# A change to a kernel

A Trainium2 kernel in raw Bass. Each change is traced through the code before it is run; then its result is given, and at the end why.

## The inputs

From the reference program:

~~~python
D_MODEL = 1024
BATCH = 1
SEQ = 256
DEPTH = 4
DEC_BATCH = 1
DEC_SEQ = 1024
PAST_LEN = 512
GRID_W = 64
N_MIXERS = 3
N_A = (DEPTH + 2) // 3
N_B = (DEPTH + 1) // 3
N_C = DEPTH // 3
BRANCH = D_MODEL
HEAD_DIM = 64
N_HEADS = BRANCH // HEAD_DIM
KV_HEADS = 4
GROUPS = N_HEADS // KV_HEADS
MLA_Q_LORA = 384
MLA_KV_LORA = 256
MLA_NOPE = 64
MLA_ROPE = 32
MLA_V = HEAD_DIM
WINDOW = 128
Q_BLOCK = 128
ROPE_THETA = 10000.0
EPS = 1e-6
NEG_INF = -1e30
MLA_IN = MLA_Q_LORA + MLA_KV_LORA + MLA_ROPE + BRANCH
GQA_IN = N_HEADS * HEAD_DIM + 2 * KV_HEADS * HEAD_DIM + BRANCH
kernel_name = "hybrid_diffusion_prefix_mla_gqa_swa_step"
F32 = jnp.float32
_drawn_inputs = setup_inputs
def setup_inputs(seed: int = 0) -> dict:
    key = jax.random.key(seed)
    ks = jax.random.split(key, 26)
    nrm = jax.random.normal
    D = D_MODEL
    return {
        "x_prompt": nrm(ks[0], (BATCH, SEQ, D), F32),
        "x_sample": nrm(ks[1], (DEC_BATCH, DEC_SEQ, D), F32),
        "cache_mla_ckv": nrm(ks[2], (DEC_BATCH, N_A, PAST_LEN, MLA_KV_LORA), F32),
        "cache_mla_kpe": nrm(ks[3], (DEC_BATCH, N_A, PAST_LEN, MLA_ROPE), F32),
        "cache_gqa_k": nrm(ks[4], (DEC_BATCH, N_B, PAST_LEN, KV_HEADS, HEAD_DIM), F32),
        "cache_gqa_v": nrm(ks[5], (DEC_BATCH, N_B, PAST_LEN, KV_HEADS, HEAD_DIM), F32),
        "cache_swa_k": nrm(ks[6], (DEC_BATCH, N_C, PAST_LEN, KV_HEADS, HEAD_DIM), F32),
        "cache_swa_v": nrm(ks[7], (DEC_BATCH, N_C, PAST_LEN, KV_HEADS, HEAD_DIM), F32),
        "c": nrm(ks[8], (DEC_BATCH, D), F32),
        "c_ctx": nrm(ks[9], (D,), F32),
        "norm_g": 1.0 + 0.1 * nrm(ks[10], (DEPTH, D), F32),
        "w_ada": 0.5 * D ** -0.5 * nrm(ks[11], (DEPTH, D, 3 * D), F32),
        "b_ada": 0.01 * nrm(ks[12], (DEPTH, 3 * D), F32),
        "w_out": BRANCH ** -0.5 * nrm(ks[13], (DEPTH, BRANCH, D), F32),
        "mla_w_in": D ** -0.5 * nrm(ks[14], (N_A, D, MLA_IN), F32),
        "mla_q_norm": 1.0 + 0.1 * nrm(ks[15], (N_A, MLA_Q_LORA), F32),
        "mla_w_uq": MLA_Q_LORA ** -0.5 * nrm(ks[16], (N_A, MLA_Q_LORA, N_HEADS * (MLA_NOPE + MLA_ROPE)), F32),
        "mla_kv_norm": 1.0 + 0.1 * nrm(ks[17], (N_A, MLA_KV_LORA), F32),
        "mla_w_ukv": MLA_KV_LORA ** -0.5 * nrm(ks[18], (N_A, MLA_KV_LORA, N_HEADS * (MLA_NOPE + MLA_V)), F32),
        "gqa_w_in": D ** -0.5 * nrm(ks[19], (N_B, D, GQA_IN), F32),
        "gqa_q_norm": 1.0 + 0.1 * nrm(ks[20], (N_B, HEAD_DIM), F32),
        "gqa_k_norm": 1.0 + 0.1 * nrm(ks[21], (N_B, HEAD_DIM), F32),
        "swa_w_in": D ** -0.5 * nrm(ks[22], (N_C, D, GQA_IN), F32),
        "swa_sink": nrm(ks[23], (N_C, N_HEADS), F32),
        "final_norm_g": 1.0 + 0.1 * nrm(ks[24], (D,), F32),
    }
def setup_inputs(seed=0):
    import zlib
    import numpy as np
    out = dict(_drawn_inputs(seed))
    spreads = {}
    factors = {'cache_mla_ckv': 8.0,
     'cache_mla_kpe': 8.0,
     'cache_gqa_k': 8.0,
     'cache_gqa_v': 8.0,
     'cache_swa_k': 6.772,
     'cache_swa_v': 5.69,
     'b_ada': 4.088,
     'mla_q_norm': 8.0,
     'gqa_q_norm': 8.0,
     'swa_sink': 8.0}
    for name, (base, spread) in spreads.items():
        noise = np.random.default_rng([zlib.crc32(name.encode()), seed]).standard_normal(out[name].shape)
        drawn = base * np.exp(spread * noise) if base else spread * noise
        out[name] = __import__('jax').numpy.asarray(drawn.astype(out[name].dtype))
    for name, factor in factors.items():
        out[name] = (out[name] * factor).astype(out[name].dtype)
    return out
~~~

## The kernel

This version passes the check below. Parts that the changes do not touch are left out, as marked.

~~~python
from contextlib import ExitStack
import numpy as np
import concourse.bass as bass
from concourse import mybir
ALU = mybir.AluOpType
ACT = mybir.ActivationFunctionType
AX = mybir.AxisListType
F32 = mybir.dt.float32
F16 = mybir.dt.float16
P = 128
BANK = 512
D = 1024
KD = D // P
LAT, CTX, PAST = 1024, 256, 512
TOK = LAT + CTX
KEYS = PAST + TOK
NKT = KEYS // P
HEADS, KVH, HD = 16, 4, 64
QLORA, KVLORA, ROPE = 384, 256, 32
MLA_QK = HD + ROPE
# ... lines 21 to 24 left out
MAX_UNIT = 16.0
# ... lines 26 to 33 left out
        self.base = 0
    def done(self, n):
        self.base += n
def above_zero(value):
    return not isinstance(value, int) or value > 0
def peeled(eng, n, body):
    body(0, True, n == 1)
    if n > 3:
        with eng.Fori(1, n - 1) as i:
            body(i, False, False)
    else:
        for i in range(1, n - 1):
            body(i, False, False)
    if n > 1:
        body(n - 1, False, True)
def at(i, n=1):
    return slice(i, i + n) if isinstance(i, int) else bass.ds(i, n)
class Program:
    def __init__(self, nc, I, O):
        self.nc, self.I, self.O = nc, I, O
# ... lines 54 to 56 left out
        sb = lambda name, shape, dt: self.top.enter_context(nc.sbuf_tensor(name, shape, dt))
# ... lines 58 to 65 left out
        self.par = sb("params", [P, DEPTH * KD + KD + DEPTH * 24 + 2 * 3 + 2 * 2 + 4 + 16], F32)
        self.sc = sb("silu_c", [P, KD, 2], F32)
        self.ada = sb("ada", [P, 2, 24, 2], F32)
# ... lines 69 to 88 left out
        sb = lambda name, shape, dt: stack.enter_context(self.nc.sbuf_tensor(f"{name}_{n}", shape, dt))
# ... lines 90 to 127 left out
    def start(self, nxt, CK, cache):
        nc, I, S = self.nc, self.I, self.sem
        stack, sb, bank = self.phase()
# ... lines 131 to 134 left out
        s_row, s_ev = S("ada_row"), S("ada_row_taken")
# ... lines 136 to 144 left out
        own = sb("ada_w", [P, 2, 3, KD, P], F32)
# ... lines 146 to 165 left out
        NC = len(TOK_CHUNKS)
        parts = [(c, k) for c in range(NC) for k in range(KD)]
# ... lines 168 to 172 left out
        with nc.Block() as block:
# ... lines 174 to 195 left out
            def _(act):
# ... lines 197 to 218 left out
                for n in range(NC * KD):
                    k, cols, made, gain, shift = place(n)
# ... lines 221 to 282 left out
            def _(dve):
# ... lines 284 to 304 left out
                def product(n):
                    k, cols, made, gain, shift = place(n)
# ... lines 307 to 309 left out
                def low(n):
                    k, cols, made, gain, shift = place(n)
# ... lines 312 to 381 left out
    def out_norm(self, layer, nxt=(), kind=None, CK=None, cache=None):
        nc, I, S = self.nc, self.I, self.sem
        final = kind is None
        stack, sb, bank = self.phase()
# ... lines 386 to 398 left out
        s_whi, s_wlo, s_z, s_ev = S("w_hi"), S("w_lo"), S("z_ready"), S("z_taken")
# ... lines 400 to 405 left out
        NC = len(TOK_CHUNKS)
        done, bank_of, last_in = (0, KD), [], {}
# ... lines 408 to 690 left out
    def project(self, T, KT, weights, rhs, chunks, ring_n, groups, slots, nxt, v_weights=None, begun=False):
        nc = self.nc
        N = chunks[-1][0] + chunks[-1][1]
        stack, sb, bank = self.phase()
        S = self.sem
# ... lines 696 to 726 left out
        s_whi, s_wlo, s_z, s_ev = S("w_hi"), S("w_lo"), S("z_ready"), S("z_taken")
# ... lines 728 to 745 left out
        turn = 0
        for g in groups:
            g["last"] = g["tiles"][-1]
            for t in g["tiles"]:
                owner[t] = g
            if "gate" in g:
                slot = g["last"] % ring_n
# ... lines 753 to 759 left out
            turn = g["s3"] = max(turn, g["s2b"] + (1 if nrm or rope else 0))
# ... lines 761 to 766 left out
                cum["add"] += len(g["tiles"]) - 1
# ... lines 768 to 1007 left out
        s_zn.done(sum(1 for g in posts if g.get("norm") and g.get("rope")))
# ... lines 1009 to 1016 left out
    def values(self, KT, W, lhs, first_kt, cache, new_v, kind, Q, K, pro=None):
        nc = self.nc
        stack, sb, bank = self.phase()
        S = self.sem
# ... lines 1021 to 1042 left out
        with nc.Block() as block:
# ... lines 1044 to 1064 left out
            def _(act):
# ... lines 1066 to 1072 left out
                for n in range(made):
                    kt = first_kt + n
# ... lines 1075 to 1088 left out
            def _(dve):
# ... lines 1090 to 1096 left out
                for n in range(made):
                    kt = first_kt + n
# ... lines 1099 to 1135 left out
    def middle(self, layer_n, CQ, CK, Q, K, pro):
        nc, I = self.nc, self.I
        stack, sb, bank = self.phase()
        S = self.sem
        ROPES, NOPES, KEYT = 4, 8, 8
        SLOTS, DEPTH_W, LANDING, BATCH = 5, 4, 4, 5
        uq, uk, uv = I["mla_uq"][layer_n], I["mla_uk"][layer_n], I["mla_uv"][layer_n]
        QK_, KK_ = QLORA // P, KVLORA // P
# ... lines 1144 to 1160 left out
        units = [(t, kind, j, c0, n) for t, (kind, j) in enumerate(tiles) for c0, n in columns_of[kind]]
# ... lines 1162 to 1173 left out
        for w, t in enumerate(weighted):
            kind, j = tiles[t]
            src = {"rope": uq[j % 12], "nope": uq[(4 + j) % 12], "key": uk[j]}[kind]
            nk = KK_ if kind == "key" else QK_
            after = done_with[weighted[w - DEPTH_W]] if w >= DEPTH_W else 0
            turn = weighted[w - DEPTH_W] + 1 if w >= DEPTH_W else -1
# ... lines 1180 to 1215 left out
        s_whi, s_wlo, s_z, s_ev = S("w_hi"), S("w_lo"), S("z_ready"), S("z_taken")
# ... lines 1217 to 1248 left out
        with nc.Block() as block:
            @block.sync
            def _(sp):
                def load(n):
                    if above_zero(n - LANDING + 1):
                        sp.wait_ge(s_wlo.h, s_wlo.base + n - LANDING + 1)
                    _, _, src, _, nk, _, _ = pieces[n]
# ... lines 1256 to 1292 left out
            def _(act):
                pro["act_first"](act)
                def split_hi(n):
                    _, _, _, dst, nk, after, _ = pieces[n]
# ... lines 1297 to 1301 left out
                for t in range(-1, NT):
# ... lines 1303 to 1309 left out
                    for u in of_tile[t]:
# ... lines 1311 to 1324 left out
                        elif kind == "value":
                            act.activation(staged[batch_of(j) % 2][:, :, 0, j % BATCH], src.rearrange("p (h d) -> p h d", d=HD),
                                           ACT.Copy, scale=1.0 / W_SCALE).then_inc(s_hi.h, 1)
# ... lines 1328 to 1341 left out
            def _(dve):
                pro["dve_first"](dve)
                def split_lo(n):
                    _, _, _, dst, nk, after, _ = pieces[n]
# ... lines 1346 to 1350 left out
                for t in range(-1, NT):
# ... lines 1352 to 1356 left out
                    for u in of_tile[t]:
# ... lines 1358 to 1362 left out
                        if kind == "value":
                            out = staged[batch_of(j) % 2][:, :, :, j % BATCH]
                            dve.scalar_tensor_tensor(out[:, :, 1], src.rearrange("p (h d) -> p h d", d=HD), 1.0 / W_SCALE,
                                                     out[:, :, 0], ALU.mult, ALU.subtract).then_inc(s_lo.h, 1)
# ... lines 1367 to 1379 left out
                    if t in turns_cos:
# ... lines 1381 to 1383 left out
                        dve.wait_ge(s_ev.h, s_ev.base + evicted[done_with[2 * g + 1]])
                        dve.tensor_tensor(ob[:, 0], z[:, 2 * g], self.cos[:], ALU.mult)
                        dve.tensor_tensor(ob[:, 1], z[:, 2 * g + 1], self.cos[:], ALU.mult).then_inc(s_d.h, 1)
                    if t in turns_sin:
# ... lines 1388 to 1391 left out
                        dve.tensor_tensor(y, z[:, 2 * g], self.sin[:], ALU.mult).then_inc(s_d.h, 1)
                    if t in turns_sum:
# ... lines 1394 to 1396 left out
                        dve.tensor_tensor(ob[:, 1], ob[:, 1], y, ALU.add).then_inc(s_st2.h, 1)
# ... lines 1398 to 1400 left out
            def _(pool):
                self.wait_gates(pool)
                pool.memset(K[MLA_QK:MLA_QK + 1, :, 1, :], MAX_UNIT).then_inc(s_row.h, 1)
# ... lines 1404 to 1407 left out
            def _(pe):
                for u, (t, kind, j, c0, n) in enumerate(units):
# ... lines 1410 to 1415 left out
                    if u >= 3:
                        if units[u - 3][1] == "rope":
                            pe.wait_ge(s_ev.h, s_ev.base + evicted[u - 2])
                        else:
                            pe.wait_ge(s_lo.h, s_lo.base + split[u - 2])
                    for h0 in range(0, n, BANK):
                        hn = min(BANK, n - h0)
                        cols = slice(c0 + h0, c0 + h0 + hn)
# ... lines 1424 to 1448 left out
    def wait_gates(self, eng):
        for sem, stored in self.gates_out:
            eng.wait_ge(sem.h, stored)
# ... lines 1452 to 1459 left out
        for dst, src in moves:
# ... lines 1461 to 1464 left out
        for dst, src in ((Q[:, h % 3, 0], q), (Q[0:HD, h % 3, 1], q[0:HD])):
# ... lines 1466 to 1469 left out
        for dst, src in ((K[0:HD, kv % 2, 0], k[0:HD]), (K[HD:P, kv % 2, 0], k[0:HD]), (K[0:HD, kv % 2, 1], k[HD:P])):
            sp.dma_start(dst, src).then_inc(s_lk.h, 16)
    def attention(self, kind, Q, K, ada_layer, nxt, make_values, v_home=None, o_home=None):
        nc = self.nc
        S = self.sem
        stack, sb, bank = self.phase()
        mla, swa = kind == 0, kind == 2
        scale = (MLA_QK if mla else HD) ** -0.5
        mrow = MLA_QK if mla else HD
        wide = 3 * P + KD * 32
        VC = 2 * HD + 1
        if v_home is None:
            V = sb("v_lo_hi_one", [P, 2, NKT, VC + 1], F16)
# ... lines 1483 to 1489 stand in the diff
            rows = self.cos[:, 0:3 * P]
            sc32 = self.cos[:, 3 * P:3 * P + KD * 32].rearrange("p (k m) -> p k m", k=KD)
            A = self.ada[:, ada_layer % 2]
            ada_bias = self.par[:, self.off_b + 24 * ada_layer:self.off_b + 24 * (ada_layer + 1)]
        if swa:
            sink = self.par[:, self.par.shape[1] - 16:]
            es32 = sb("exp_sink", [P, 3, 3, 4], F32)
            sink_raw = sb("sink_raw", [P, HEADS], F32)
# ... lines 1498 to 1501 left out
        units = [(0, 512), (512, 512), (LAT, CTX)]
# ... lines 1503 to 1525 left out
        NS = len(steps)
        last_of = {u: max(j for j, s in enumerate(steps) if s[0] == u) for u in range(3)}
        def maxima_of(u):
            q0, nq = units[u]
            found = []
            for t in range(nq // P):
                if u == 2:
                    found.append(("max", u, t, 0, PAST + LAT, CTX, []))
                elif not swa:
                    found += [("max", u, t, c, c * 512, 512, []) for c in range(3)]
                else:
                    i = q0 // P + t
                    lo, hi = max(i - 1, 0), min(i + 1, LAT // P - 1)
                    masks = ([(0, 1)] if lo == i - 1 else []) + ([((hi - lo) * P, 0)] if hi == i + 1 else [])
                    found += [("max", u, t, 0, 0, PAST, []), ("max", u, t, 1, PAST + lo * P, (hi - lo + 1) * P, masks)]
            return found
        first_of = {u: min(j for j, s in enumerate(steps) if s[0] == u) for u in range(3)}
# ... lines 1543 to 1560 stand in the diff
                made = [(0, e) for e in own[j]] + [(1, e) for e in ahead[j]]
                if j in out_step[b]:
                    made.append((0, ("out", out_step[b][j])))
# ... lines 1564 to 1570 stand in the diff
        ring = [(b, n) for b in range(2) for n in range(len(stream[b]))]
        ring += [None] * (-len(ring) % R)
        place = {bn: n for n, bn in enumerate(ring) if bn}
        before_all = [e for step in ahead for e in step]
# ... lines 1575 to 1577 left out
        def items(b, j, last):
            if last and b == 1:
                return [n for n in at_step[b][j] if stream[b][n][0] == 0 and stream[b][n][1][0] != "out"]
            return at_step[b][j]
        def entry_bank(i, b, n):
            if isinstance(i, int) and i < 0:
                return MB[sum(d for d, e in stream[b][:n]) % 2]
# ... lines 1585 to 1593 stand in the diff
                return so_far(p + P2, on_pool) - so_far(P2 - 1, on_pool)
            return sum(((q % NS) in pooled) == on_pool for q in range(p + 1))
        def wait_lo(eng, i, p):
            on_pool = (p % P2) % NS in pooled
            s = s_pp if on_pool else s_pl
            eng.wait_ge(s.h, s.base + i * so_far(P2 - 1, on_pool) + so_far(p, on_pool))
# ... lines 1600 to 1603 left out
        s_row, s_sc, s_p32, s_ph, s_pl, s_av = (S("ones_beside_v"), S("scores"), S("p_f32"), S("p_hi"), S("p_lo"), S("pv"))
        s_me, s_red, s_m4, s_neg, s_mr = S("max_entry"), S("max_part"), S("max_row"), S("neg_max"), S("m_in_q")
        s_ev, s_den, s_rd, s_on = S("o_taken"), S("den_sink"), S("rden"), S("o_normed")
        s_tr, s_og, s_oh, s_ol = S("o_turned"), S("o_gated"), S("o_hi"), S("o_lo")
        s_es, s_raw = S("exp_sink"), S("sink_raw")
# ... lines 1609 to 1617 left out
        def wait_head(pe, pair, b):
            h = pair * 2 + b
            if mla:
                pe.wait_ge(s_ld[b].h, s_ld[b].base + pair * 64 + 96)
            else:
# ... lines 1623 to 1633 stand in the diff
            sp.dma_start(V[:, b, :, 0:HD], src[:, 1]).then_inc(s_lv[b].h, 16)
        def load_ada(sp, group, b):
            if ada:
                src = self.I["w_ada"][at(group + ada_layer * KD), :, :, b * (KD // 2):(b + 1) * (KD // 2)]
                sp.dma_start(aw[:, b], src.rearrange("a p r k m -> (a p) r k m")).then_inc(s_la[b].h, 16)
        def load_gate(sp, tile):
            sp.dma_start(G[:], self.GS[at(tile)].rearrange("a p n -> (a p) n")).then_inc(s_lg.h, 16)
# ... lines 1641 to 1653 left out
        def take_ada(dve, mb, group):
            out = A[:, at(group * 3, 3), :]
            dve.tensor_tensor(out, mb[:, 0:6].rearrange("p (r c) -> p r c", r=3),
                              ada_bias[:, at(group * 3, 3)].unsqueeze(2).to_broadcast([P, 3, 2]), ALU.add
                              ).then_inc(s_at.h, 1)
# ... lines 1659 to 1666 stand in the diff
                m -= R
# ... lines 1668 to 1674 stand in the diff
                    return
        def wait_taken(pe, i, b, n):
            e = stream[b][n][1]
            if e[0] == "out":
                u = e[1]
                pair = i if u == 0 else i - 1
                if not above_zero(pair + 1):
                    return False
                pe.wait_ge(s_og.h, s_og.base + pair * 3 + u + 1)
# ... lines 1684 to 1690 stand in the diff
            elif hb == 1:
                pe.wait_ge(s_ar.h, s_ar.base + pair + 1)
            elif above_zero(pair):
                pe.wait_ge(s_at.h, s_at.base + pair)
            else:
                return False
            return True
# ... lines 1698 to 1703 left out
        def gate_out(dve, mb, pair, u):
# ... lines 1705 to 1709 left out
            dve.tensor_tensor(og[:, q0:q0 + nq], mb[:, 0:nq], G[:, q0:q0 + nq], ALU.mult).then_inc(s_og.h, 1)
# ... lines 1711 to 1718 left out
        def emit_entry(pe, i, b, n):
            mb = entry_bank(i, b, n)
# ... lines 1721 to 1728 left out
            hd, k = pair * 2 + hb, order.index(e)
# ... lines 1730 to 1732 left out
            if e[0] == "max":
                _, u, t, c, k0, nk, masks = e
# ... lines 1735 to 1755 left out
            else:
                u = e[1]
                r = mb.bitcast(F16)
                pe.wait_ge(s_neg.h, s_neg.base + hd * 3 + nturn[k] + 1)
# ... lines 1760 to 1763 left out
        def take_entry(dve, i, b, n):
            e = stream[b][n][1]
            if e[0] == "out":
                pair = i if e[1] == 0 else i - 1
                if above_zero(pair + 1):
                    gate_out(dve, entry_bank(i, b, n), pair, e[1])
                return
            pair, hb = head_of(i, b, n)
            hd, k = pair * 2 + hb, order.index(e)
            if e[0] == "ada" and hb == 0 and above_zero(pair):
                dve.wait_ge(s_me.h, s_me.base + hd * NE + k + 1)
                take_ada(dve, entry_bank(i, b, n), pair - 1)
            if e[0] == "ada" and hb == 1:
                if above_zero(pair):
                    dve.wait_ge(s_at.h, s_at.base + pair)
                dve.wait_ge(s_me.h, s_me.base + hd * NE + k + 1)
                dve.tensor_copy(rows, entry_bank(i, b, n)[:, 0:3 * P]).then_inc(s_ar.h, 1)
            if e[0] != "max":
                return
            _, u, t, c, k0, nk, masks = e
            o = turn_order[u]
            par = (3 * hb + o) % 2
            dve.wait_ge(s_me.h, s_me.base + hd * NE + k + 1)
# ... lines 1787 to 1805 stand in the diff
                return
            pair, hb = head_of(i, b, n)
            hd, k = pair * 2 + hb, order.index(e)
            u = e[1]
            q0, nq = units[u]
            o, nt = turn_order[u], nq // P
            r = entry_bank(i, b, n).bitcast(F16)
            act.wait_ge(s_me.h, s_me.base + hd * NE + k + 1)
            act.activation(Q[mrow:mrow + 1, q_slot(hd, hb), 0 if mla else 1, q0:q0 + nq], r[0:1, 0:nq], ACT.Copy
                           ).then_inc(s_mr.h, 1)
            if swa:
                act.wait_ge(s_neg.h, s_neg.base + hd * 3 + o + 1)
                if above_zero(hd - 2):
                    act.wait_ge(s_rd.h, s_rd.base + (hd - 3) * 3 + u + 1)
                act.activation(es32[:, hd % 3, u, 0:nt], negm[:, (3 * hb + o) % 2, 0:nt], ACT.Exp, scale=scale * MAX_UNIT,
                               bias=sink[:, at(hd)]).then_inc(s_es.h, 1)
        def values_first(pool):
            pool.memset(negm[:], 0.0).then_inc(s_nz.h, 1)
            pool.memset(V[:, :, :, 2 * HD:], 1.0).then_inc(s_row.h, 1)
        def maxima_first(dve):
            if swa:
                self.wait_gates(dve)
                dve.tensor_scalar(sink_raw[:], sink, 1.0 / scale, None, ALU.mult).then_inc(s_raw.h, 1)
# ... lines 1829 to 1831 left out
        before = [n for n, (d, e) in enumerate(stream[1]) if d == 1]
# ... lines 1833 to 1839 left out
        halves = [slice(0, KD // 2), slice(KD // 2, KD)]
        landing = [sb(f"next_w_f32_{n}", [P, KD // 2, P], F32)[:] for n in range(2 if swa else 1)]
        if not swa:
# ... lines 1843 to 1849 stand in the diff
        rd = sb("recip_den", [P, 2, 4], F32)
        if o_home is None:
            o_n = sb("o_normed", [P, TOK // P, P], F32)
# ... lines 1853 to 1858 left out
        with nc.Block() as block:
            @block.sync
            def _(sp):
# ... lines 1862 to 1864 left out
                def body(i, first, last):
                    for j in range(2):
                        if last and j == 1:
                            continue
                        h = i * 2 + j
                        kv = (i + j) // 2
                        if above_zero(h * NS):
                            sp.wait_ge(s_sc.h, s_sc.base + h * NS)
                        if mla:
                            if not (first and j == 0):
                                self.load_qk(sp, Q, K, h + 1, 1 - j)
                        else:
                            if h + 2 < HEADS:
                                self.load_q(sp, Q, h + 2)
                            if h % 4 == 1 and h + 3 < HEADS:
                                self.load_k(sp, K, h // 4 + 1)
                        if above_zero(h * NS):
                            sp.wait_ge(s_av.h, s_av.base + h * NS)
                        load_v(sp, h + 1, kv, 1 - j)
                        load_ada(sp, i + j, 1 - j)
                        if j == 0 and not first:
                            sp.wait_ge(s_og.h, s_og.base + i * 3)
                            load_gate(sp, i)
                pairs_of_heads(sp, body)
                for b in range(3):
                    if not mla:
                        sp.wait_ge(s_lq[b].h, s_lq[b].base + 32 * len(range(b, HEADS, 3)))
                for b in range(2):
                    if mla:
                        sp.wait_ge(s_ld[b].h, s_ld[b].base + 64 * NB + 32)
                    else:
                        sp.wait_ge(s_lk[b].h, s_lk[b].base + 48 * (KVH // 2))
                    sp.wait_ge(s_lv[b].h, s_lv[b].base + 32 * NB)
                    if ada:
                        sp.wait_ge(s_la[b].h, s_la[b].base + 16 * NB)
                sp.wait_ge(s_lg.h, s_lg.base + 16 * NB)
            @block.tensor
            def _(pe):
                def pv(i, p):
                    q = p % P2
                    b = q // NS
                    u, blocks, cols = steps[q % NS]
                    g = i * P2 + p
                    un = 3 * b + u - (6 if p < 0 else 0)
                    wait_lo(pe, i, p)
                    first = q % NS == first_of[u]
                    if not above_zero(g):
                        pe.wait_ge(s_row.h, s_row.base + 1)
                    if first and u == 0:
                        pe.wait_ge(s_lv[b].h, s_lv[b].base + i * 32 + 32)
                    if first and above_zero(i * 6 + un):
                        pe.wait_ge(s_ev.h, s_ev.base + i * 6 + un)
                    fresh = first
                    for kt, q0, nq, off, _ in blocks:
                        for j in range(nq // P):
# ... lines 1920 to 1935 stand in the diff
                            g = i * P2 + p
                            todo = items(b, p % NS, last)
                            if p % NS == first_of[u]:
                                pe.wait_ge(s_mr.h, s_mr.base + (i * 2 + b) * 3 + turn_order[u] + 1)
                            if above_zero(g - 1):
                                pe.wait_ge(s_ph.h, s_ph.base + g - 1)
                            for n, (kt, q0, nq, off, masks) in enumerate(blocks):
                                dst = SB[p % 2][:, off // BANK, off % BANK:off % BANK + nq]
                                ops = pairs(i * 2 + b, b, slice(kt * P, (kt + 1) * P), slice(q0, q0 + nq))
                                for m, (lhs, rhs) in enumerate(ops):
                                    scored = pe.matmul(dst, lhs, rhs, start=(m == 0),
                                                       stop=(m == len(ops) - 1),
                                                       skip_group_check=swa)
                                for m, (mo, which) in enumerate(masks):
                                    scored = pe.matmul(SB[p % 2][:, mo // BANK, mo % BANK:mo % BANK + P], negi,
                                                       mask_below if which else mask_above, start=False,
                                                       stop=True, skip_group_check=True)
                                if n == 0:
                                    for k in todo[:1]:
                                        emit_entry(pe, i, b, k)
# ... lines 1956 to 1968 stand in the diff
                                turn_out(pe, MB[0], NB - 1, 0)
                pairs_of_heads(pe, body)
                if ada:
# ... lines 1972 to 1974 left out
                pe.wait_ge(s_ph.h, s_ph.base + HEADS * NS)
                for u in range(2):
                    q0, nq = units[u]
                    if u == 1:
                        pe.wait_ge(s_og.h, s_og.base + 3 * NB - 2)
# ... lines 1980 to 1986 left out
                            pe.matmul(bank[0][:, u], self.w0[:, 0, a, k], self.H[:, h, k, q0:q0 + nq],
                                      start=(k == 0 and m == 0), stop=(k == KD - 1 and m == 2))
            @block.scalar
# ... lines 1990 to 2031 stand in the diff
                    u = steps[q % NS][0]
                    if q % NS != last_of[u]:
                        return
                    un = 3 * (q // NS) + u - (6 if e < 0 else 0)
                    b = q // NS
                    nt = units[u][1] // P
# ... lines 2038 to 2065 stand in the diff
                        if last and NS <= p < P2 and out_step[1].get(p % NS) == 0:
                            gate_out(dve, MB[0], NB - 1, 0)
                    if first:
                        self.next_lo(dve, nx)
                pairs_of_heads(dve, body)
                if ada:
                    dve.wait_ge(s_me.h, s_me.base + HEADS * NE + 1)
                    take_ada(dve, MB[1], KD - 1)
                    dve.wait_ge(s_at.h, s_at.base + KD)
                    dve.scalar_tensor_tensor(A[:, KD:2 * KD, :], A[:, KD:2 * KD, :], 1.0,
                                             self.norm_g(ada_layer).unsqueeze(2).to_broadcast([P, KD, 2]),
                                             ALU.add, ALU.mult).then_inc(s_fin.h, 1)
# ... lines 2078 to 2080 left out
            def _(pool):
# ... lines 2082 to 2086 left out
                def norm(i, un):
                    b, u = (un // 3) % 2, un % 3
                    q0, nq = units[u]
                    nt, n = nq // P, i * 6 + un
                    pool.wait_ge(s_ev.h, s_ev.base + n + 1)
                    pool.wait_ge(s_rd.h, s_rd.base + n + 1)
                    if b == 0 and above_zero(i):
                        pool.wait_ge(s_tr.h, s_tr.base + i * 3 + u - 2)
# ... lines 2095 to 2124 stand in the diff
        for b in range(2):
            if mla:
                s_ld[b].done(64 * NB + 32)
# ... lines 2128 to 2131 left out
        for b in range(3):
            if not mla:
                s_lq[b].done(32 * len(range(b, HEADS, 3)))
        G_ = HEADS * NS
        for s in (s_sc, s_p32, s_ph, s_av):
            s.done(G_)
# ... lines 2138 to 2144 stand in the diff
            s.done(3 * NB)
        s_ol.done(3 * NB + 3)
        if swa:
            for s in (s_es, s_den):
                s.done(3 * HEADS)
# ... lines 2150 to 2156 left out
def build(nc, I, O):
# ... lines 2158 to 2161 left out
    for layer, kind in enumerate(KINDS):
        n = seen[kind]
        seen[kind] += 1
        own = ExitStack()
        def head_slots():
            return (own.enter_context(nc.sbuf_tensor(f"q_slots_{layer}", [P, 2 if kind == 0 else 3, 2, TOK], F16)),
                    own.enter_context(nc.sbuf_tensor(f"k_slots_{layer}", [P, 2, 2, KEYS], F16)))
# ... lines 2169 to 2261 left out
def kernel(**inputs):
# ... lines 2263 to 2266 left out
    ins = {}
# ... lines 2268 to 2297 left out
    for name in ("gqa", "swa"):
        w = a[f"{name}_w_in"][0]
        q, k, v, gate = np.split(w, [D, D + KVH * HD, D + 2 * KVH * HD], axis=1)
        cols = []
# ... lines 2302 to 2318 left out
    I = {k: nc.dram_tensor("in_" + k, v.shape, F32, kind="ExternalInput").ap() for k, v in ins.items()}
# ... lines 2320 to 2333 left out
~~~

## The check

Each version is built for the chip and then run in the instruction-level simulator with its race detector on. The run must end, and the outputs must be finite and agree with the reference within bounds. A version can fail by a data race, a semaphore race, a deadlock, NaN or inf, wrong values, a read of memory that it has not written, or a refusal by the build. The simulator fills memory that was never written with NaN and refuses most reads of bytes that still belong to an earlier tile.

## Change 1, to the kernel above

~~~diff
--- before.py
+++ after.py
@@ -1483,7 +1483,6 @@
         else:
             V = v_home[:].rearrange("p s k n -> p (s k n)")[:, 0:2 * NKT * (VC + 1)].rearrange("p (b t c) -> p b t c", b=2, c=VC + 1)
         mx = sb("max_parts", [P, 3, 4, 3], F32)
-        m4 = sb("max_rows", [P, 3, 4], F32)
         negm = sb("neg_max", [P, 2, P + 4], F16)
         ada = ada_layer is not None
         if ada:
@@ -1543,18 +1542,18 @@
         a_, b_, c_ = maxima_of(0), maxima_of(1), maxima_of(2)
         turn = lambda u: ("turn", u)
         parts = {0: 2 if swa else 3, 1: 2 if swa else 3, 2: 1}
-        out_step = [{3: 1, 4: 2}, {8: 0}] if swa else [{5: 1, 6: 2}, {10: 0}]
+        out_step = [{4: 1, 5: 2}, {8: 0}] if swa else [{5: 1, 6: 2}, {11: 0}]
         mod = [("ada",)] if ada else []
         if swa:
-            own = [b_[4:6], b_[6:8] + c_[:1], c_[1:] + [turn(1)], [turn(2)], [], [], [], [], []]
-            ahead = [[], [], a_[:1], a_[1:2], a_[2:4], a_[4:7], a_[7:] + b_[:1], [turn(0)] + b_[1:3], mod + b_[3:4]]
+            own = [b_[4:6] + c_[:1], c_[1:] + b_[6:7], [turn(2)] + b_[7:], [turn(1)], [], [], [], [], []]
+            ahead = [[], [], [], a_[:2], a_[2:4], a_[4:6], a_[6:], b_[:3], [turn(0)] + b_[3:4] + mod]
         else:
-            own = [b_[5:7], b_[7:9] + c_[:1], c_[1:] + b_[9:11], b_[11:] + [turn(2)], [turn(1)]] + [[]] * 8
-            ahead = [[]] * 4 + [a_[:2], a_[2:4], a_[4:6], a_[6:8], a_[8:10], a_[10:] + b_[:1], mod + b_[1:2],
-                                [turn(0)] + b_[2:3], b_[3:5]]
+            own = [b_[5:7] + c_[:1], c_[1:] + b_[7:9], b_[9:11], [turn(2)] + b_[11:], [turn(1)]] + [[]] * 8
+            ahead = [[]] * 4 + [a_[:2], a_[2:4], a_[4:6], a_[6:8], a_[8:10], a_[10:], b_[:2], mod + b_[2:3],
+                                [turn(0)] + b_[3:5]]
         order = [e for step in ahead for e in step] + [e for step in own for e in step]
         NE = len(order)
-        NM = NE - 3 - ada
+        NM = NE - 6 - ada
         stream, at_step = [[], []], [[], []]
         for b in range(2):
             for j in range(NS):
@@ -1564,7 +1563,8 @@
                 at_step[b].append(list(range(len(stream[b]), len(stream[b]) + len(made))))
                 stream[b] += made
         count = lambda k, which: sum(e[0] in which for e in order[:k])
-        nmax = [count(k, ("max",)) for k in range(NE + 1)]
+        last_max = [e for u in range(3) for e in maxima_of(u)[-1:]]
+        nmax = [sum(e[0] == "max" and e not in last_max for e in order[:k]) for k in range(NE + 1)]
         nturn = [count(k, ("turn",)) for k in range(NE + 1)]
         turns = [e[1] for e in order if e[0] == "turn"]
         turn_order = {u: n for n, u in enumerate(turns)}
@@ -1585,9 +1585,9 @@
             return MB[place[b, n] % R]
         P2 = 2 * NS
         NB = HEADS // 2
-        fours = next(n for n in range(P2) if (P2 - 4 * n) % 3 == 0)
-        slot = [p % 3 for p in range(P2 - 4 * fours)] + [p % 4 for p in range(4 * fours)]
-        back = [next(d for d in range(1, P2) if slot[p - d] == slot[p]) for p in range(P2)]
+        LAG = 3
+        def slot(i, p):
+            return (i * P2 + p) % 4
         pooled = [0, 2, 4, 6] if swa else [1, 3, 5, 7, 9, 11]
         def so_far(p, on_pool):
             if p < 0:
@@ -1623,11 +1623,8 @@
                 pe.wait_ge(s_lq[h % 3].h, s_lq[h % 3].base + 32 * (h // 3 + 1))
                 pe.wait_ge(s_lk[h // 4 % 2].h, s_lk[h // 4 % 2].base + 48 * (h // 8 + 1))
         def pairs_of_heads(eng, body):
-            if mla:
-                peeled(eng, NB, body)
-            else:
-                for i in range(NB):
-                    body(i, i == 0, i == NB - 1)
+            for i in range(NB):
+                body(i, i == 0, i == NB - 1)
         def load_v(sp, h, kv, b):
             src = self.VS[at(h if mla else kv)].rearrange("a p s t c -> (a p) s t c")
             sp.dma_start(V[:, b, :, HD:2 * HD], src[:, 0]).then_inc(s_lv[b].h, 16)
@@ -1659,8 +1656,9 @@
         def wait_bank(pe, i, b, n):
             if isinstance(i, int) and i < 0:
                 earlier = [m for m in range(n) if stream[b][m][0] == 1]
-                if len(earlier) >= 2:
-                    wait_taken(pe, i, b, earlier[-2])
+                for m in earlier[-2::-2]:
+                    if wait_taken(pe, i, b, m):
+                        return
                 return
             m = place[b, n]
             while True:
@@ -1668,7 +1666,8 @@
                 if m < 0:
                     m, i = m + len(ring), i - 1
                 if isinstance(i, int) and i < 0:
-                    pe.wait_ge(s_red.h, s_red.base + sum(e[0] == "max" for e in before_all))
+                    pe.wait_ge(s_red.h, s_red.base + nmax[len(before_all)])
+                    pe.wait_ge(s_neg.h, s_neg.base + 1)
                     pe.wait_ge(s_mr.h, s_mr.base + sum(e[0] == "turn" for e in before_all))
                     return
                 if ring[m] is not None and wait_taken(pe, i, *ring[m]):
@@ -1684,7 +1683,9 @@
                 return True
             pair, hb = head_of(i, b, n)
             hd, k = pair * 2 + hb, order.index(e)
-            if e[0] == "max":
+            if e in last_max:
+                pe.wait_ge(s_neg.h, s_neg.base + hd * 3 + turn_order[e[1]] + 1)
+            elif e[0] == "max":
                 pe.wait_ge(s_red.h, s_red.base + hd * NM + nmax[k + 1])
             elif e[0] == "turn":
                 pe.wait_ge(s_mr.h, s_mr.base + hd * 3 + nturn[k + 1])
@@ -1787,19 +1788,24 @@
             nt = units[u][1] // P
             if not above_zero(hd):
                 dve.wait_ge(s_nz.h, s_nz.base + 1)
-            dve.tensor_reduce(mx[:, o, t, c:c + 1], entry_bank(i, b, n)[:, 0:nk], AX.X, ALU.max).then_inc(s_red.h, 1)
-            if t == nt - 1 and c == parts[u] - 1:
-                dve.wait_ge(s_red.h, s_red.base + hd * NM + nmax[k + 1])
-                dve.tensor_reduce(m4[:, o, 0:nt], mx[:, o, 0:nt, 0:parts[u]], AX.X, ALU.max).then_inc(s_m4.h, 1)
-                dve.wait_ge(s_m4.h, s_m4.base + hd * 3 + o + 1)
-                if swa:
-                    if above_zero(hd * 3 + o - 1):
-                        dve.wait_ge(s_es.h, s_es.base + hd * 3 + o - 1)
-                    dve.tensor_scalar(negm[:, par, 0:nt], m4[:, o, 0:nt], sink_raw[:, at(hd)], -1.0 / MAX_UNIT,
-                                      ALU.max, ALU.mult).then_inc(s_neg.h, 1)
-                else:
-                    dve.tensor_scalar(negm[:, par, 0:nt], m4[:, o, 0:nt], -1.0 / MAX_UNIT, None, ALU.mult
-                                      ).then_inc(s_neg.h, 1)
+            mb = entry_bank(i, b, n)
+            found = dve.tensor_reduce(mx[:, o, t, c:c + 1], mb[:, 0:nk], AX.X, ALU.max)
+            if e not in last_max:
+                found.then_inc(s_red.h, 1)
+                return
+            found.then_inc(s_m4.h, 1)
+            dve.wait_ge(s_red.h, s_red.base + hd * NM + nmax[k])
+            dve.wait_ge(s_m4.h, s_m4.base + hd * 6 + 2 * o + 1)
+            dve.tensor_reduce(mb[:, 0:nt], mx[:, o, 0:nt, 0:parts[u]], AX.X, ALU.max).then_inc(s_m4.h, 1)
+            dve.wait_ge(s_m4.h, s_m4.base + hd * 6 + 2 * o + 2)
+            if swa:
+                if above_zero(hd * 3 + o - 1):
+                    dve.wait_ge(s_es.h, s_es.base + hd * 3 + o - 1)
+                dve.tensor_scalar(negm[:, par, 0:nt], mb[:, 0:nt], sink_raw[:, at(hd)], -1.0 / MAX_UNIT,
+                                  ALU.max, ALU.mult).then_inc(s_neg.h, 1)
+            else:
+                dve.tensor_scalar(negm[:, par, 0:nt], mb[:, 0:nt], -1.0 / MAX_UNIT, None, ALU.mult
+                                  ).then_inc(s_neg.h, 1)
         def copy_rows(act, i, b, n):
             e = stream[b][n][1]
             if e[0] != "turn":
@@ -1843,7 +1849,7 @@
             landing.append(self.cos[:, wide:wide + KD // 2 * P].rearrange("p (k m) -> p k m", m=P))
         nx += [(landing[n], nxt[1][:, k], self.w0[:, 1, :, k]) for n, k in enumerate(halves)]
         G = sb("gate_rows", [P, TOK], F32)
-        p32 = sb("p_f32", [P, 2, 1024], F32)
+        p32 = sb("p_f32", [P, 3, 1024], F32)
         ph = sb("p_hi", [P, 4, 1024], F16)
         pl = sb("p_lo", [P, 4, 1024], F16)
         o_raw = sb("o_den", [P, 2, 4, HD + 1], F32)
@@ -1920,16 +1926,16 @@
                             t = (q0 - units[u][0]) // P + j
                             o = OB[:, t * (HD + 1):(t + 1) * (HD + 1)]
                             sel = slice(off + j * P, off + j * P + P)
-                            pe.matmul(o, ph[:, slot[q], sel], V[:, b, kt, HD:VC], start=fresh, stop=False,
+                            pe.matmul(o, ph[:, slot(i, p), sel], V[:, b, kt, HD:VC], start=fresh, stop=False,
                                       skip_group_check=True)
                             fresh = False
-                            pe.matmul(o[:, 0:HD], ph[:, slot[q], sel], V[:, b, kt, 0:HD], start=False, stop=False,
+                            pe.matmul(o[:, 0:HD], ph[:, slot(i, p), sel], V[:, b, kt, 0:HD], start=False, stop=False,
                                       skip_group_check=True)
-                            ins = pe.matmul(o, pl[:, slot[q], sel], V[:, b, kt, HD:VC], start=False, stop=True,
+                            ins = pe.matmul(o, pl[:, slot(i, p), sel], V[:, b, kt, HD:VC], start=False, stop=True,
                                             skip_group_check=True)
                     ins.then_inc(s_av.h, 1)
                 def body(i, first, last):
-                    for p in range(P2 + 2):
+                    for p in range(P2 + LAG):
                         if p < P2:
                             b = p // NS
                             u, blocks, cols = steps[p % NS]
@@ -1956,13 +1962,14 @@
                             scored.then_inc(s_sc.h, 1)
                             for k in todo[1:2]:
                                 emit_entry(pe, i, b, k)
-                        if (p >= 2 or not first) and (p < P2 or last):
-                            pv(i, p - 2)
+                        if (p >= LAG or not first) and (p < P2 or last):
+                            pv(i, p - LAG)
                         if p < P2:
                             for k in todo[2:]:
                                 emit_entry(pe, i, b, k)
                             if last and b == 1 and p % NS in out_step[1] and out_step[1][p % NS] == 0:
                                 pe.wait_ge(s_red.h, s_red.base + HEADS * NM)
+                                pe.wait_ge(s_neg.h, s_neg.base + 3 * HEADS)
                                 pe.wait_ge(s_mr.h, s_mr.base + 3 * HEADS)
                                 if ada:
                                     pe.wait_ge(s_ar.h, s_ar.base + KD)
@@ -1990,42 +1997,42 @@
             def _(act):
                 act.preload_act_table_set(ORDER_SET)
                 def take_o(i, p):
-                    q = (p - 2) % P2
+                    q = (p - LAG) % P2
                     u = steps[q % NS][0]
                     if q % NS == last_of[u]:
-                        un = 3 * (q // NS) + u - (6 if p < 2 else 0)
+                        un = 3 * (q // NS) + u - (6 if p < LAG else 0)
                         nt = units[u][1] // P
-                        act.wait_ge(s_av.h, s_av.base + i * P2 + p - 1)
+                        act.wait_ge(s_av.h, s_av.base + i * P2 + p - LAG + 1)
                         if above_zero(i * 6 + un - 1):
                             act.wait_ge(s_on.h, s_on.base + i * 6 + un - 1)
                         act.activation(o_raw[:, un % 2, 0:nt].rearrange("p t c -> p (t c)"), OB[:, 0:nt * (HD + 1)],
                                        ACT.Copy).then_inc(s_ev.h, 1)
                 def body(i, first, last):
-                    for p in range(P2 + (2 if last else 0)):
+                    for p in range(P2 + (LAG if last else 0)):
                         if p < P2:
                             b = p // NS
                             cols = steps[p % NS][2]
                             g = i * P2 + p
                             src = SB[p % 2][:].rearrange("p b n -> p (b n)")[:, 0:cols]
+                            for k in items(b, p % NS, last):
+                                copy_rows(act, i, b, k)
                             act.wait_ge(s_sc.h, s_sc.base + g + 1)
-                            if above_zero(g - 1):
-                                wait_lo(act, i, p - 2)
-                            act.activation(p32[:, p % 2, 0:cols], src, ACT.Exp, scale=scale).then_inc(s_p32.h, 1)
-                        if p >= 2 or not first:
+                            if above_zero(g - 2):
+                                wait_lo(act, i, p - 3)
+                            act.activation(p32[:, g % 3, 0:cols], src, ACT.Exp, scale=scale).then_inc(s_p32.h, 1)
+                        if p >= LAG or not first:
                             take_o(i, p)
                         if p < P2:
-                            if above_zero(g - back[p] + 1):
-                                act.wait_ge(s_av.h, s_av.base + g - back[p] + 1)
-                            act.activation(ph[:, slot[p], 0:cols], src, ACT.Exp, scale=scale).then_inc(s_ph.h, 1)
-                            for k in items(b, p % NS, last):
-                                copy_rows(act, i, b, k)
+                            if above_zero(g - 3):
+                                act.wait_ge(s_av.h, s_av.base + g - 3)
+                            act.activation(ph[:, slot(i, p), 0:cols], src, ACT.Exp, scale=scale).then_inc(s_ph.h, 1)
                     if first:
                         self.next_hi(act, nx)
                 pairs_of_heads(act, body)
             @block.vector
             def _(dve):
                 def inverse(i, p, first):
-                    e = p - 3
+                    e = p - LAG - 1
                     if e < 0 and first:
                         return
                     q = e % P2
@@ -2038,28 +2045,25 @@
                     dve.wait_ge(s_ev.h, s_ev.base + i * 6 + un + 1)
                     den = o_raw[:, un % 2, 0:nt, HD]
                     if swa:
-                        hd = i * 2 + b - (2 if e < 0 else 0)
-                        dve.wait_ge(s_es.h, s_es.base + hd * 3 + turn_order[u] + 1)
-                        dve.tensor_tensor(rd[:, un % 2, 0:nt], den, es32[:, hd % 3, u, 0:nt], ALU.add
-                                          ).then_inc(s_den.h, 1)
                         dve.wait_ge(s_den.h, s_den.base + i * 6 + un + 1)
-                        den = rd[:, un % 2, 0:nt]
                     dve.reciprocal(rd[:, un % 2, 0:nt], den).then_inc(s_rd.h, 1)
                 def body(i, first, last):
-                    for p in range(P2 + (3 if last else 0)):
+                    for p in range(P2 + (LAG + 1 if last else 0)):
                         b = p // NS
                         found = items(b, p % NS, last) if p < P2 else []
-                        for k in found[:2]:
+                        for k in found[:1]:
                             take_entry(dve, i, b, k)
                         if p <= P2 and not (first and p == 0) and (p - 1) % P2 % NS not in pooled:
                             q = (p - 1) % P2
                             cols = steps[q % NS][2]
                             g = i * P2 + p - 1
                             dve.wait_ge(s_ph.h, s_ph.base + g + 1)
-                            if above_zero(g - back[q] + 1):
-                                dve.wait_ge(s_av.h, s_av.base + g - back[q] + 1)
-                            dve.tensor_tensor(pl[:, slot[q], 0:cols], p32[:, q % 2, 0:cols], ph[:, slot[q], 0:cols],
+                            if above_zero(g - 3):
+                                dve.wait_ge(s_av.h, s_av.base + g - 3)
+                            dve.tensor_tensor(pl[:, g % 4, 0:cols], p32[:, g % 3, 0:cols], ph[:, g % 4, 0:cols],
                                               ALU.subtract).then_inc(s_pl.h, 1)
+                        for k in found[1:2]:
+                            take_entry(dve, i, b, k)
                         inverse(i, p, first)
                         for k in found[2:]:
                             take_entry(dve, i, b, k)
@@ -2095,30 +2099,44 @@
                     pool.tensor_tensor(o_n[:, q0 // P:q0 // P + nt, HD * b:HD * b + HD], o_raw[:, un % 2, 0:nt, 0:HD],
                                        rd[:, un % 2, 0:nt].unsqueeze(2).to_broadcast([P, nt, HD]), ALU.mult
                                        ).then_inc(s_on.h, 1)
+                def add_sink(i, un):
+                    if not swa:
+                        return
+                    b, u = (un // 3) % 2, un % 3
+                    hd, nt = i * 2 + un // 3, units[u][1] // P
+                    den = o_raw[:, un % 2, 0:nt, HD]
+                    pool.wait_ge(s_ev.h, s_ev.base + i * 6 + un + 1)
+                    pool.wait_ge(s_es.h, s_es.base + hd * 3 + turn_order[u] + 1)
+                    pool.tensor_tensor(den, den, es32[:, hd % 3, u, 0:nt], ALU.add).then_inc(s_den.h, 1)
                 def p_lo(i, p):
                     g = i * P2 + p
                     cols = steps[p % NS][2]
                     pool.wait_ge(s_ph.h, s_ph.base + g + 1)
-                    if above_zero(g - back[p] + 1):
-                        pool.wait_ge(s_av.h, s_av.base + g - back[p] + 1)
-                    pool.tensor_tensor(pl[:, slot[p], 0:cols], p32[:, p % 2, 0:cols], ph[:, slot[p], 0:cols],
+                    if above_zero(g - 3):
+                        pool.wait_ge(s_av.h, s_av.base + g - 3)
+                    pool.tensor_tensor(pl[:, g % 4, 0:cols], p32[:, g % 3, 0:cols], ph[:, g % 4, 0:cols],
                                        ALU.subtract).then_inc(s_pp.h, 1)
                 def body(i, first, last):
                     for b in range(2):
                         for j in range(NS):
+                            for u in range(3):
+                                done = last_of[u] + LAG
+                                un = 3 * b + u - 3 * (done // NS)
+                                if done % NS == j and (i or un >= 0):
+                                    add_sink(i, un)
+                                un = 3 * b + u - 3 * ((done + 1) // NS)
+                                if (done + 1) % NS == j and (i or un >= 0):
+                                    norm(i, un)
                             if j in pooled:
                                 p_lo(i, b * NS + j)
-                            if j in (1, 2) and not (first and b == 0):
-                                norm(i, 3 * b - 3 + j)
-                            if j == last_of[0] + 3:
-                                norm(i, 3 * b)
                             if b == 0 and not first and j in out_step[0]:
                                 split_out(pool, i - 1, out_step[0][j])
                         if b == 1:
                             split_out(pool, i, 0)
                     if last:
-                        norm(i, 4)
-                        norm(i, 5)
+                        for un in (4, 5):
+                            add_sink(i, un)
+                            norm(i, un)
                         split_out(pool, i, 1)
                         split_out(pool, i, 2)
                 pairs_of_heads(pool, body)
@@ -2138,7 +2156,7 @@
         s_pl.done(NB * so_far(P2 - 1, False))
         s_pp.done(NB * so_far(P2 - 1, True))
         s_row.done(1); s_nz.done(1); s_me.done(HEADS * NE); s_red.done(HEADS * NM)
-        s_m4.done(3 * HEADS)
+        s_m4.done(6 * HEADS)
         for s in (s_neg, s_mr, s_ev, s_rd, s_on):
             s.done(3 * HEADS)
         for s in (s_tr, s_og, s_oh):
~~~

### Trace

1. Hunks in order.
- `m4` goes.
- `out_step`, `own`, `ahead` are rescheduled, and `NM = NE - 6 - ada`.
- `last_max` is new, and `nmax` excludes it.
- `slot(i, p)` is g%4 and `LAG = 3`; `back` and `fours` go.
- `pairs_of_heads` is always unrolled.
- `wait_bank` and `wait_taken` use `s_neg` for last maxima.
- `take_entry` reduces into the PSUM bank `mb`; `s_m4` counts 6 per head.
- `p32` has 3 slots.
- PE `pv` lags by 3. ACT runs `copy_rows` first, and `take_o` lags by 3.
- DVE `inverse` lags by 4 and the sink add leaves it. Pool gains `add_sink`, and `norm` moves.

2. Tables. The mla case has NS=13 by its list lengths and swa has 9. For mla, `a_` has 12 entries in steps 4 to 9. `b_` is cut 2, 1, 2 ahead, then 2, 2, 2, 1 of its own, which is 12. `c_` is split over steps 0 and 1. For swa, `a_` is 2+2+2+2, `b_` is 3+1+2+1+1 = 8 and `c_` is 1+1. Nothing is lost or doubled. Turns come in the order 0, 2, 1, so `turn_order` is {0:0, 2:1, 1:2}. Last maxima occur in the same order: a, c (step 1), b (step 3 mla, 2 swa). The indices on `s_neg` and `s_m4` therefore match the order of increments.

3. Counts. Does `NM` equal the `s_red` increments per head? NE is maxima plus 3 turns plus ada. Three last maxima now signal `s_m4`, which leaves NE-6-ada. Each unit gives `s_m4` two increments, and the waits are `hd * 6 + 2 * o + 1` and `+ 2`; `done(6 * HEADS)` agrees.

4. PSUM scratch. `dve.tensor_reduce(mb[:, 0:nt], mx...)` writes a bank that the same engine just read. The wait on `s_m4` 2o+1 orders that read first, and `s_red` `nmax[k]` covers the earlier parts in `mx`. The 2o+2 wait then precedes `tensor_scalar`. The operands are legal: VectorE may write PSUM with 4-byte elements, and `tensor_scalar` has one PSUM tensor, its sink scalar lying in SBUF. The declaration of MB is left out; its `bitcast(F16)` use fits fp32.

5. Can PE rewrite that bank before `negm` is made? The Trainium skill's PSUM page states that a PE write meeting a VectorE access in one bank and quadrant is an error. The release for a last maximum is now `s_neg ... turn_order[e[1]] + 1`, which fires after the final read. The first ring round adds `s_neg.base + 1`; `ahead` holds just one last maximum, a's. The last pair's `turn_out(pe, MB[0], NB - 1, 0)` adds `s_neg` 3*HEADS. In the prelude `earlier[-2::-2]` walks the same alternating bank. All four release paths are covered.

6. `negm` has two slots. Entry n overwrites n-2, whose turn sits earlier on PE than n's maximum. For mla, b's last (n=2, step 3) follows turn(0) at the prior step 12; c's next (n=4) follows turn(1) at step 4. MATMULs complete in program order, and the `s_me` wait carries that. swa also waits on `s_es`.

7. `p32`. ACT at g writes g%3, last read by lo(g-3). `if above_zero(g - 2): wait_lo(act, i, p - 3)` starts at g=3. At i=1, p=0, `so_far(-3)` gives total(P2-3) minus the total, so the target names lo(g-3). DVE and Pool both read `g % 3`, with DVE's g already i*P2+p-1.

8. `ph` and `pl`. The slot g%4 was last read by pv(g-4); the wait is `s_av >= g-3`, from g=4. swa has P2=18, not a multiple of 4, but `slot` uses the global g, negative p included. pv runs p-3 = -3..P2-4 normally and to P2-1 on the last pair (`range(P2 + LAG)`). `un` subtracts 6 for negative p: swa unit 2, p=-1, gives -1 and waits `s_ev` i*6-1, the previous unit.

9. Does ACT's earlier `copy_rows` close a cycle? At swa step 3, PE emits turn(1) as todo[0], waiting for `s_neg` from DVE step 2, entry index 1. DVE there needs `s_ph` of step 1, which ACT has issued before. PE's score needs ph(p-2) and, at a unit's first step, `s_mr` of that unit's turn. At step 8 turn(0) is todo[0]; b's entry, ada and out follow. A later entry reusing turn's bank needs `s_mr`, which ACT now issues before its exp. At mla step 3, turn(2) precedes b's last, and c's last was taken at step 1. No cycle appears.

10. Output chain. For swa unit 0, last step 3: pv on PE at 6, `take_o` on ACT at 6, `add_sink` on Pool at j=6, inverse on DVE at 7, `norm` at j=7, out at 8. Unit 1: 10%9=1, norm at 2, out at 4. Unit 2: 2, 3, 5. For mla, norms fall at 9, 2 and 3, outs at 11, 5 and 6. Pool's norm waits for DVE's inverse in the same step, and DVE before it needs entries, ph of the prior step and, by `s_av >= g-3`, pv of older steps. On the last pair DVE runs to P2+3, so e reaches P2-1, while Pool finishes un 4 and 5.

11. `add_sink` with un=-2: -2//3 = -1, hd = 2i-1, parity 0, matching n=6i-2. It waits on `s_ev` and `s_es`. DVE waits on `s_den` before the reciprocal; `norm` waits on `s_rd`. Does ACT overwrite `es32` under Pool's read? ACT waits on `s_rd` of hd-3, and that reciprocal waited on `s_den`. All Pool operands are SBUF. `o_raw` is reused only after `s_on`.

12. Loads. swa's ada entry now follows the step-8 `s_sc` increment, so does `load_ada` overwrite `aw` early? It also sits behind `s_av >= h * NS`, and pv of that last step is issued at step 2 of the next head, behind the ada matmul on PE. `load_v` uses the same wait. Gate rows wait on `s_og` i*3, reached at step 5 or 6, well before the next use.

13. Unrolling mla makes every `i` an int, as in the first peeled trip. Space: `p32` adds 4096 bytes per partition and `m4` returns 48. Too many allocations are left out to form a total; 12 KiB of `p32` is modest against about 208 KiB usable.

14. No fault was found. The riskiest access is the reduction into `mb`; `wait_taken`'s `s_neg` branch closes it. The space total and the hidden helpers remain open. The forecast is a pass.

Verdict before the run: it passes the check (chance of passing: 82 in 100).

### Result

The version passed the check. It also gave the right result on a Trainium2 chip.

## Why change 1 passed

A near version failed with a data race:

~~~text
PsumBankConflict: PSUM bank conflict (core 0): PE WRITE(bank2) and the earlier Activation READ(bank2) both use PSUM bank 4, partitions 0-31, and nothing orders them: the earlier instruction is Activation instruction #230 and engine PE is only synchronized with Activation instructions through #227.
Prior Instruction I-11531 : ACT Activation wait:S[s_max_entry]>=30 out=[dt.float16@q_slots_0_set+492032:[[5120, 1], [1, 512]]] in=[dt.float16@bank2_set:[[2048, 1], [1, 512]], 0, 1, 0] func=ActivationFunctionType.Copy  update:S[s_m_in_q]++1
[cut]
~~~

From that version to this one:

~~~diff
--- before.py
+++ after.py
@@ -1546,9 +1546,9 @@
         mod = [("ada",)] if ada else []
         if swa:
-            own = [b_[4:6], b_[6:8] + c_[:1], c_[1:], [turn(1)], [turn(2)], [], [], [], []]
-            ahead = [[], [], a_[:1], a_[1:2], a_[2:3], a_[3:5], a_[5:], b_[:3], [turn(0)] + b_[3:4] + mod]
+            own = [b_[4:6] + c_[:1], c_[1:] + b_[6:7], [turn(2)] + b_[7:], [turn(1)], [], [], [], [], []]
+            ahead = [[], [], [], a_[:2], a_[2:4], a_[4:6], a_[6:], b_[:3], [turn(0)] + b_[3:4] + mod]
         else:
-            own = [b_[5:7], b_[7:9] + c_[:1], c_[1:] + b_[9:11], b_[11:], [turn(2)], [turn(1)]] + [[]] * 7
-            ahead = [[]] * 4 + [a_[:2], a_[2:3], a_[3:5], a_[5:7], a_[7:9], a_[9:11], a_[11:] + b_[:2], mod + b_[2:3],
+            own = [b_[5:7] + c_[:1], c_[1:] + b_[7:9], b_[9:11], [turn(2)] + b_[11:], [turn(1)]] + [[]] * 8
+            ahead = [[]] * 4 + [a_[:2], a_[2:4], a_[4:6], a_[6:8], a_[8:10], a_[10:], b_[:2], mod + b_[2:3],
                                 [turn(0)] + b_[3:5]]
         order = [e for step in ahead for e in step] + [e for step in own for e in step]
~~~

`s_me` is one counter for the entries of all heads (`s_me.done(HEADS * NE)`), and the entries of two neighbouring heads interleave on it. A reader waits for `hd * NE + k + 1`, with k from `order`, which puts a head's `ahead` entries before its `own`. This holds only if every own entry is emitted before the next head's first `ahead` entry. Now mla has `own` `[turn(1)]` and `ahead` `a_[:2]` both at step 4; swa has them meet at step 3. `made = [(0, e) for e in own[j]] + [(1, e) for e in ahead[j]]` puts own first.

The near version broke this. The ACT output offset 492032 is 96·5120 + 512: mla row 96, slot 0, column 512, so `turn(1)`. NE is 26 + 3 + 1 = 30, so its wait of 30 means head 0, last entry. There `[turn(2)]` stood at step 4 and `[turn(1)]` at step 5. `turn(2)` was entry 29, and head 1's first two maxima made 30 and 31. `turn(1)` came 32nd, so its wait could be met two entries early. ACT read bank2 before PE wrote it, and nothing ordered that PE write after the read.

The counting rule comes from the code and the conflict from the message. The increment line is left out; the PE write being `turn(1)`'s own is likely.

The trace in hindsight. The forecast was right. Yet the real risk was only partly closed: step 2 checked the order of `s_neg` and `s_m4`, and step 6 leaned on "the `s_me` wait carries that", but no step counted `s_me` increments across two heads. That count is 30 for `turn(1)` of mla head 0, with head 1's first maximum 31st. Step 10 rested on `last_of` values from the left-out `steps`, inferred from the removed lines. Step 13's space total and the left-out helpers were open. The pass settles that it fits, and that no cycle or conflict was met in this run.

To carry over. When a schedule interleaves two heads' entries on one counting semaphore, list the real order of increments and check that each wait's index matches it, above all where one head's last entries meet the next head's first.
